# A change to a kernel

A Trainium2 kernel in raw Bass. Each change is traced through the code before it is run; then its result is given, and at the end why.

## The inputs

From the reference program:

~~~python
D_MODEL = 1024
BATCH = 1
SEQ = 512
DEPTH = 2
D_FF = 2816
N_MOD = 9
SSD_INNER = 1024
SSD_HEADDIM = 64
SSD_HEADS = SSD_INNER // SSD_HEADDIM
SSD_GROUPS = 2
SSD_STATE = 128
SSD_CONV = 5
SSD_CHUNK = 128
CONV_CH = SSD_INNER + 2 * SSD_GROUPS * SSD_STATE
MLA_HEADS = 8
QK_NOPE = 128
QK_ROPE = 64
V_DIM = 128
Q_LORA = 512
KV_LORA = 256
ATTN_WIDTH = MLA_HEADS * V_DIM
Q_BLOCK = 128
ROPE_THETA = 10000.0
IN_SPLITS = (SSD_INNER, CONV_CH, 2 * SSD_HEADS, Q_LORA, KV_LORA + QK_ROPE)
IN_COLS = sum(IN_SPLITS)
MIX_WIDTH = SSD_INNER + ATTN_WIDTH
EPS = 1e-6
kernel_name = 'hybrid_ssd_mla_macaron_encoder'
~~~

The reference program's inputs, by name, type and shape:

~~~text
x: float32 [1, 512, 1024]
c: float32 [1, 1024]
positions: int32 [1, 512]
ada_w: float32 [2, 1024, 9216]
ada_b: float32 [2, 9216]
norm_g: float32 [2, 3, 1024]
ffn_w_gate: float32 [2, 2, 1024, 2816]
ffn_w_up: float32 [2, 2, 1024, 2816]
ffn_w_down: float32 [2, 2, 2816, 1024]
w_in: float32 [2, 1024, 3424]
conv_w: float32 [2, 5, 1536]
conv_b: float32 [2, 1536]
dt_bias: float32 [2, 2, 16]
a_log: float32 [2, 2, 16]
d_skip: float32 [2, 16]
ssd_norm_g: float32 [2, 1024]
q_norm_g: float32 [2, 512]
w_q_b: float32 [2, 512, 1536]
kv_norm_g: float32 [2, 256]
w_kv_b: float32 [2, 256, 2048]
attn_norm_g: float32 [2, 1024]
w_out: float32 [2, 2048, 1024]
final_norm_g: float32 [1024]
~~~

## The kernel

This version passes the check below. Parts that the changes do not touch are left out, as marked.

~~~python
from contextlib import ExitStack
import numpy as np
import concourse.bass as bass
from concourse import mybir
F32 = mybir.dt.float32
F32R = mybir.dt.float32r
I32 = mybir.dt.int32
ACT = mybir.ActivationFunctionType
ALU = mybir.AluOpType
AXX = mybir.AxisListType.X
P = 128
DEPTH = 2
SEQ = 512
DM = 1024
DFF = 2816
KC = DM // P
FC = DFF // P
TC = SEQ // P
# ... lines 19 to 22 left out
KSZ = 5
CCH = (DM + 2 * GRP * NST) // P
MH = 8
NOPE, ROPE, VD = 128, 64, 128
QL, KVL = 512, 256
QC, KVC = QL // P, KVL // P
EPS = 1e-6
SOFT = 4 * TC
ATT_SCALE = float(NOPE + ROPE) ** -0.5
THETA = 10000.0
ITEM = 8 * P
# ... lines 34 to 36 left out
MX_ITEMS = 1 + CCH + 8 + QC + KVC + 1 + KC + 2 * 5 + KC
FF_ITEMS = UP_ITEMS + DN_ITEMS
NI = 2 * FF_ITEMS + MX_ITEMS
assert NI % 2 == 0 and FF_ITEMS % 2 == 0
TR = [0, 1] + list(range(4, CCH))
I_DT, I_CONV, I_Z = 0, 1, 1 + CCH
I_QA = I_Z + 8
I_KV = I_QA + QC
I_KR = I_KV + KVC
I_OS = I_KR + 1
I_MLA = I_OS + KC
I_OA = I_MLA + 10
P_CW = 0
P_CB = P_CW + CCH * KSZ
P_NG = P_CB + CCH
P_SG = P_NG + 3 * KC
P_QG = P_SG + KC
P_KG = P_QG + QC
P_AG = P_KG + KVC
P_AB = P_AG + KC
P_DB = P_AB + 72
# ... lines 58 to 64 stand in the diff
C1 = 6.28125
C2 = float(np.array([np.array([TWO_PI - C1], np.float32).view(np.int32)[0] & -4096], np.int32).view(np.float32)[0])
C3 = float(TWO_PI - C1 - C2)
ROUND = 1.5 * 2.0 ** 23
PI_IN = 3.1415925
class Signal:
    def __init__(self, sem, per, first=0):
        self.sem, self.per, self.first = sem, per, first
    def at(self, layer, n):
        return layer * self.per + (self.first + n)
# ... lines 75 to 81 left out
def build_trunk(nc, xT, cT, pos, invf, consts, params, finalg, w_up, w_dn, w_mx, w_ada, out):
# ... lines 83 to 85 left out
    def at(name, shape, dt, off):
        return nc.alloc_sbuf_tensor_at(name, shape, dt, offset=off)
# ... lines 88 to 96 left out
    hH = sb("h_hi", [P, KC, SEQ], F32R)
    hL = sb("h_lo", [P, KC, SEQ], F32R)
    raw = [sb(f"w_raw{j}", [P, ITEM]) for j in range(2)]
    wH = [sb(f"w_hi{j}", [P, ITEM], F32R) for j in range(2)]
    wL = [sb(f"w_lo{j}", [P, ITEM], F32R) for j in range(2)]
# ... lines 102 to 105 left out
    par = sb("par", [P, NPAR])
    fing = sb("fing", [P, KC])
    mod = sb("mod", [P, 3, 3, KC])
# ... lines 109 to 114 left out
    stat = sb("norm_stat", [P, 2, 2, TC])
# ... lines 116 to 118 left out
    R0 = top[0]
    K = 1024
# ... lines 121 to 126 left out
    sq = at("scaled", [P, KC, SEQ], F32, R0)
    rawq = at("q_kv_raw", [P, 7, SEQ], F32, R0)
# ... lines 129 to 153 left out
    ofm = at("att_out", [P, MH, SEQ], F32, R0)
    qaH = at("qa_hi", [P, QC, SEQ], F32R, R0 + 16 * K)
    qaL = at("qa_lo", [P, QC, SEQ], F32R, R0 + 24 * K)
    ckH = at("ckv_hi", [P, KVC, SEQ], F32R, R0 + 32 * K)
    ckL = at("ckv_lo", [P, KVC, SEQ], F32R, R0 + 36 * K)
    krH = at("kr_hi", [P, SEQ], F32R, R0 + 40 * K)
    krL = at("kr_lo", [P, SEQ], F32R, R0 + 42 * K)
    kH = at("k_hi", [P, 4, SEQ], F32R, H0)
    kL = at("k_lo", [P, 4, SEQ], F32R, H0 + 8 * K)
    vH = at("v_hi", [P, TC, 4 * VD], F32R, H0 + 16 * K)
    vL = at("v_lo", [P, TC, 4 * VD], F32R, H0 + 24 * K)
    qnH = at("qn_hi", [P, 4, SEQ], F32R, R0 + 60 * K)
# ... lines 166 to 171 stand in the diff
    ptL = at("pT_lo", [P, TC, SEQ], F32R, A0 + 8 * K)
    lsq = at("lora_sq", [P, 6, SEQ], F32, A0)
    pr = at("probs", [P, 4, SEQ], F32, A0 + 16 * K)
# ... lines 175 to 181 left out
    ps = ctx.enter_context(nc.psum_tensor("banks", [P, 8, SEQ], F32))
    cs_dram = nc.dram_tensor("cs_rows_dram", (2, HEADS, SEQ), F32, kind="Internal").ap()
    def sem(name, per=0, first=0):
        return Signal(ctx.enter_context(nc.semaphore(name)), per, first)
# ... lines 186 to 190 left out
    w_used = sem("w_used", NI, 2)
# ... lines 192 to 204 left out
    x_new = sem("x_new", 4 * KC, 2)
# ... lines 206 to 218 left out
    v_step = sem("v_step", DVE_STEPS)
# ... lines 220 to 259 left out
    l_sq = sem("lora_sq_done", 6)
    l_sum = sem("lora_sum", 2)
    l_ms = sem("lora_ms", 2)
    l_rs = sem("lora_rstd", 2)
    l_row = sem("lora_row", 2)
# ... lines 265 to 272 left out
    k_hi = sem("k_hi_done", MH)
    k_lo = sem("k_lo_done", MH)
    v_hi = sem("v_hi_done", 2 * TC)
    v_lo = sem("v_lo_done", 2 * TC)
    qn_hi = sem("qn_hi_done", MH)
    qn_lo = sem("qn_lo_done", MH)
    s_mm = sem("scores_mm", MH * TC)
    s_mx = sem("scores_max", MH * TC)
    s_ex = sem("probs_exp", MH * TC)
    s_nm = sem("probs_done", MH * TC)
    p_tr = sem("probs_T", MH * TC)
    p_hi = sem("pT_hi_done", MH * TC)
    p_lo = sem("pT_lo_done", MH * TC)
    o_mm = sem("o_mm", MH)
    o_ev = sem("o_done", MH)
    a_sq = sem("att_sq_done", MH)
    a_add = sem("att_sq_added", MH - 1)
    a_sum = sem("att_sum", 1)
# ... lines 291 to 297 stand in the diff
    f_ms = sem("f_ms")
    f_rs = sem("f_rs")
    f_row = sem("f_row")
# ... lines 301 to 311 left out
    def _(sp):
# ... lines 313 to 331 left out
        with sp.Fori(0, DEPTH) as l:
            sp.wait_ge(x_new.sem, x_new.at(l, 0))
            sp.wait_ge(go.sem, 1)
            sp.dma_start(par[:, :], rows(params[bass.ds(l, 1), :, :])).then_inc(par_land.sem, 16)
            def item(n, src):
                sp.wait_ge(w_lo.sem, w_lo.at(l, n - 1))
                sp.wait_ge(go.sem, 1)
                slot = n % 2 if isinstance(n, int) else item.slot
                sp.dma_start(raw[slot][:, :], rows(src)).then_inc(w_land[slot].sem, 16)
            def ffn(j, first):
                up = l * (2 * UP_ITEMS) + j * UP_ITEMS
                dn = l * (2 * DN_ITEMS) + j * DN_ITEMS
                def up_items(i):
                    for q in range(4):
                        item.slot = q % 2
                        item(i * 4 + (first + q), w_up[bass.ds(up + i * 4 + q, 1), :, :])
                group = l * 3 + 1 if j == 0 else l * -3 + 3
                with sp.Fori(0, 8) as i:
                    up_items(i)
                    if j:
                        sp.wait_ge(x_new.sem, x_new.at(l, 3 * KC))
# ... lines 353 to 374 left out
    def _(gp):
# ... lines 376 to 380 left out
        for c in range(1, KC):
# ... lines 382 to 384 left out
            gp.tensor_tensor(sqs[:, :], sqs[:, :], ms[:, :], ALU.add).then_inc(sq_add.sem, 1)
        with gp.Fori(0, DEPTH) as l:
            def lo(n, slot):
                gp.wait_ge(w_hi.sem, w_hi.at(l, n + 1))
                gp.tensor_tensor(wL[slot][:, :], raw[slot][:, :], wH[slot][:, :],
                                 ALU.subtract).then_inc(w_lo.sem, 1)
            def zero(n_mod, n_x):
                gp.wait_ge(mod_sum.sem, mod_sum.at(l, n_mod))
                if n_x is not None:
                    gp.wait_ge(x_new.sem, x_new.at(l, n_x))
# ... lines 395 to 422 left out
            def y_lo_part(c):
                for b in range(2):
                    gp.wait_ge(y_hi.sem, y_hi.at(l, 2 * c + b + 1))
                    put = (slice(None), slice(4 * b, 4 * b + 4), slice(c * P, (c + 1) * P))
                    gp.tensor_tensor(hL[put], yt[:, :, :], hH[put],
                                     ALU.subtract).then_inc(y_lo.sem, 1)
# ... lines 429 to 447 left out
            def square_heads(hg):
                for h in range(4 * hg, 4 * hg + 4):
                    gp.wait_ge(o_ev.sem, o_ev.at(l, h + 1))
                    first = asum if h == 0 else asq
# ... lines 452 to 454 left out
                    if h:
                        gp.tensor_tensor(asum[:, :], asum[:, :], asq[:, :],
                                         ALU.add).then_inc(a_add.sem, 1)
                        gp.wait_ge(a_add.sem, a_add.at(l, h))
# ... lines 459 to 469 left out
    def _(act):
# ... lines 471 to 476 left out
        with act.Fori(0, DEPTH) as l:
            def hi(n, slot, nth):
                act.wait_ge(w_land[slot].sem, w_land[slot].at(l, nth * 16))
                act.wait_ge(w_used.sem, w_used.at(l, n - 1))
                act.activation(wH[slot][:, :], raw[slot][:, :], ACT.Copy).then_inc(w_hi.sem, 1)
            def root(dst, src, inverse, n, done):
                act.wait_ge(inverse.sem, inverse.at(l, n))
                act.activation(dst, src, ACT.Sqrt).then_inc(done.sem, 1)
            def norm(n):
                root(stat[:, 0, 1, :], stat[:, 0, 0, :], ms_done, n + 1, rstd_done)
                for c in range(KC):
                    act.wait_ge(u_done.sem, u_done.at(l, n * KC + c + 1))
                    act.activation(hH[:, c, :], sq[:, c, :], ACT.Identity,
                                   bias=mod[:, n, 0, c:c + 1]).then_inc(h_hi.sem, 1)
            def ffn(j, first):
# ... lines 492 to 494 left out
                with act.Fori(0, FC // 2) as i:
                    for s in range(2):
                        n, nth = i * 4 + (first + 2 * s + 2), i * 2 + (first // 2 + s + 2)
                        hi(n, 0, nth)
                        act.wait_ge(w_used.sem, w_used.at(l, i * 4 + (first + 2 * s + 1)))
# ... lines 500 to 503 left out
                        act.activation(ffH[:, bass.ds(i * 2 + s, 1), :].rearrange("p a n -> p (a n)"),
                                       prod[s][:, :], ACT.Copy).then_inc(ff_hi.sem, 1)
# ... lines 506 to 510 left out
            def ahead(n):
                while issued[0] <= n:
                    m = FF_ITEMS + issued[0]
                    hi(m, m % 2, m // 2 + 1)
                    issued[0] += 1
            def used(n):
                ahead(n + 1)
                act.wait_ge(w_used.sem, w_used.at(l, FF_ITEMS + n + 1))
# ... lines 519 to 521 left out
            act.activation(dtf[:, :], ps[0:2 * HEADS, 4, :], ACT.Copy).then_inc(dt_cp.sem, 1)
            for s in range(CCH + 2):
                if s < CCH:
# ... lines 525 to 527 left out
                    act.activation(cbuf[:, s % 2, :], ps[:, s % 2, :], ACT.Identity,
                                   bias=par[:, P_CB + s:P_CB + s + 1],
                                   scale=par[:, P_CW + s * KSZ + 2:P_CW + s * KSZ + 3]
                                   ).then_inc(cen.sem, 1)
                if s == 3:
                    act.wait_ge(d_abs.sem, d_abs.at(l, 1))
                    act.activation(sab, sab, ACT.Exp, scale=-1.0).then_inc(d_exp.sem, 1)
# ... lines 535 to 541 left out
                if s - 2 in TR:
# ... lines 543 to 546 left out
                    act.activation(dst, ps[:, 2 + c % 2, :].rearrange("p (t n) -> p t n", t=TC),
                                   ACT.Copy).then_inc(tev.sem, 1)
            ahead(I_Z + 1)
# ... lines 550 to 572 left out
            for q in range(7):
                if q == 5:
                    ahead(I_QA + q + 1)
                    load_rows(1, 0)
                used(I_QA + q)
                act.activation(rawq[:, q, :], ps[:, 2 + q % 2, :], ACT.Copy).then_inc(q_ev.sem, 1)
            ahead(I_OS + 1)
            for c in range(TC):
# ... lines 581 to 583 left out
                if c == TC - 2:
                    for q in range(6):
                        act.activation(lsq[:, q, :], rawq[:, q, :], ACT.Square
                                       ).then_inc(l_sq.sem, 1)
                act.wait_ge(y_raw.sem, y_raw.at(l, c + 1))
                for g in range(GRP):
                    act.activation(yt2[:, g * SEQ:(g + 1) * SEQ], yb[:, g * SEQ:(g + 1) * SEQ],
                                   ACT.Square, accum_out=ssq[:, g:g + 1]).then_inc(y_sq.sem, 1)
                root(ssq[:, 4:6], ssq[:, 2:4], y_ms, c + 1, y_rs)
                if c + 1 < TC:
# ... lines 594 to 602 stand in the diff
                                   ACT.Copy).then_inc(y_hi.sem, 1)
            def rope_in(r, src):
                if r:
                    act.wait_ge(rp_lo.sem, rp_lo.at(l, r))
                act.activation(rt[0][:, :], src, ACT.Copy).then_inc(rp_in.sem, 1)
            def rope_hi(r, dst):
                act.wait_ge(rp_out.sem, rp_out.at(l, r + 1))
                act.activation(dst, rt[0][:, :], ACT.Copy).then_inc(rp_hi.sem, 1)
            def rope(r, src, dst, item):
# ... lines 612 to 626 stand in the diff
                for h in range(4):
                    act.activation(kH[:, h, :], ps[:, h, :], ACT.Copy).then_inc(k_hi.sem, 1)
                used(i0 + 1)
                for t in range(TC):
                    act.activation(vH[:, t, :], ps[:, 4 + t, :], ACT.Copy).then_inc(v_hi.sem, 1)
                used(i0 + 2)
                rope(1 + 2 * hg, ps[:, 0, :], qrH[:, 0, :], i0 + 4)
                used(i0 + 3)
                for h in range(2):
                    act.activation(qnH[:, h, :], ps[:, 3 + h, :], ACT.Copy).then_inc(qn_hi.sem, 1)
                rope_in(2 + 2 * hg, ps[:, 1, :])
                used(i0 + 4)
                for h in range(2, 4):
                    act.activation(qnH[:, h, :], ps[:, 3 + h, :], ACT.Copy).then_inc(qn_hi.sem, 1)
                rope_hi(2 + 2 * hg, qrH[:, 1, :])
                ahead(i0 + 6)
                for s in range(SOFT + 4):
                    n = SOFT * hg + s
                    if s > 3 and (s - 3) % TC == 0:
# ... lines 646 to 651 stand in the diff
                        act.wait_ge(p_tr.sem, p_tr.at(l, m + 1))
                        act.activation(ptH[:, :, t * P:(t + 1) * P],
                                       ps[:, 6 + m % 2, :].rearrange("p (k n) -> p k n", k=TC),
                                       ACT.Copy).then_inc(p_hi.sem, 1)
                    if s < SOFT:
                        act.wait_ge(s_mx.sem, s_mx.at(l, n + 1))
                        if n >= 4:
                            act.wait_ge(p_tr.sem, p_tr.at(l, n - 3))
# ... lines 660 to 669 stand in the diff
        act.activation(stat[:, 0, 1, :], stat[:, 0, 0, :], ACT.Sqrt).then_inc(f_rs.sem, 1)
    @block.vector
    def _(dve):
        dve.sem_inc(prod_done.sem, 2)
# ... lines 674 to 682 left out
        def ada_piece(m, scalar, landed, own, piece=ada_in):
            for sig, n in (landed, own):
                dve.wait_ge(sig.sem, n)
            dve.scalar_tensor_tensor(acc[:, m, :], piece[:, m, :], scalar, acc[:, m, :],
                                     ALU.mult, ALU.add).then_inc(ada_done.sem, 1)
        for k in range(KC):
# ... lines 689 to 692 left out
            if k == 1:
# ... lines 694 to 696 left out
                pro(dve.tensor_scalar(kk[:, :], ang[:, :], 1.0 / TWO_PI, ROUND, ALU.mult, ALU.add))
                pro(dve.tensor_scalar(kk[:, :], kk[:, :], -ROUND, None, ALU.add))
                for part in (C1, C2, C3):
                    pro(dve.scalar_tensor_tensor(ang[:, :], kk[:, :], -part, ang[:, :],
                                                 ALU.mult, ALU.add))
                pro(dve.tensor_scalar(tmp[:, :], ang[:, :], np.pi / 2, None, ALU.add))
                pro(dve.tensor_scalar(kk[:, :], tmp[:, :], np.pi, -TWO_PI, ALU.is_gt, ALU.mult))
                pro(dve.tensor_tensor(tmp[:, :], tmp[:, :], kk[:, :], ALU.add))
# ... lines 705 to 708 left out
        dve.sem_inc(x_new.sem, 2)
        with dve.Fori(0, DEPTH) as l:
            do = Chain(dve, v_step, l)
            def modulation(g):
                dve.wait_ge(mod_sum.sem, mod_sum.at(l, g + 1))
                flat = mod[:, g, :, :].rearrange("p a c -> p (a c)")
                do(dve.tensor_tensor(flat, ps[:, 7, 0:ADA_Q],
                                     par[:, P_AB + g * ADA_Q:P_AB + (g + 1) * ADA_Q], ALU.add))
                do(dve.scalar_tensor_tensor(mod[:, g, 1, :], mod[:, g, 1, :], 1.0,
                                            par[:, P_NG + g * KC:P_NG + (g + 1) * KC],
                                            ALU.add, ALU.mult))
                if g != 1:
                    do(dve.tensor_scalar(mod[:, g, 2, :], mod[:, g, 2, :], 0.5, None, ALU.mult))
            def mean(which, bank, n, done):
                dst = stat[:, which, 0, :]
                do(dve.tensor_scalar(dst, ps[:, bank, 0:TC], 1.0 / n, EPS, ALU.mult, ALU.add))
                dve.reciprocal(dst, dst).then_inc(done.sem, 1)
# ... lines 726 to 740 left out
            def residual(d, gate, bank):
                dst = x[:, bass.ds(d, 1), :].rearrange("p a n -> p (a n)")
                dve.scalar_tensor_tensor(dst, ps[:, bank, :], gate, dst,
                                         ALU.mult, ALU.add).then_inc(x_new.sem, 1)
            def square(d, n, new):
                src = x[:, bass.ds(d, 1), :].rearrange("p a n -> p (a n)")
                dve.wait_ge(x_new.sem, x_new.at(l, new))
# ... lines 748 to 750 left out
                dve.tensor_tensor(sqs[:, :], sqs[:, :], ms[:, :], ALU.add).then_inc(sq_add.sem, 1)
            def up_chunks(i, j, first):
                for s in range(2):
                    dve.wait_ge(sg_done.sem, sg_done.at(l, i * 2 + (FC * j + s + 1)))
                    dve.wait_ge(w_used.sem, w_used.at(l, i * 4 + (first + 2 * s + 2)))
# ... lines 756 to 758 left out
                for s in range(2):
                    dve.wait_ge(ff_hi.sem, ff_hi.at(l, i * 2 + (FC * j + s + 1)))
                    ff = bass.ds(i * 2 + s, 1)
                    dve.tensor_tensor(ffL[:, ff, :].rearrange("p a n -> p (a n)"), prod[s][:, :],
                                      ffH[:, ff, :].rearrange("p a n -> p (a n)"),
                                      ALU.subtract).then_inc(ff_lo.sem, 1)
            def ffn(j, first):
# ... lines 766 to 788 left out
                with dve.Fori(0, KC // 2) as i:
                    for q in range(6):
# ... lines 791 to 795 left out
                        if q % 3 == 2:
                            d = i * 2 + q // 3
                            dve.wait_ge(w_used.sem,
# ... lines 799 to 816 left out
            def softplus_end():
# ... lines 818 to 828 left out
                for d in range(2):
                    ea = sea[:, d * HEADS:(d + 1) * HEADS].unsqueeze(1).to_broadcast([P, TC, HEADS])
                    last = dve.scalar_tensor_tensor(adv[:, d, :, :], dtv[:, d, :, :], -1.0, ea,
# ... lines 832 to 877 left out
            def add_state(dst, src, d, c, n):
# ... lines 879 to 883 left out
                dve.tensor_tensor(dst, dst, bank2(0), ALU.add).then_inc(st_up.sem, 1)
# ... lines 885 to 887 left out
            def differences(c, d):
# ... lines 889 to 891 left out
                do(dve.tensor_tensor(dec[:, d, :, :], dec[:, d, :, :], at_s, ALU.subtract))
# ... lines 893 to 911 left out
            def off_parts(c):
# ... lines 913 to 916 left out
                for d, dst in zip(dirs, (yt2, yb)):
                    ins = dve.tensor_tensor(heads(dst[:, :]), heads(bank2(2 + 2 * d)),
                                            per_head(vdec, d, c), ALU.mult)
                    if len(dirs) == 2:
                        do(ins)
                if len(dirs) == 2:
                    ins = dve.tensor_tensor(yt2[:, :], yt2[:, :], yb[:, :], ALU.add)
                ins.then_inc(off_rd.sem, 1)
                dve.wait_ge(off_rd.sem, off_rd.at(l, c + 1))
            def y_features(c, b):
# ... lines 927 to 929 left out
                gain = par[:, P_SG + 4 * b:P_SG + 4 * b + 4].unsqueeze(2).to_broadcast([P, 4, P])
# ... lines 931 to 933 left out
            for c in range(TC):
                off_parts(c)
                dve.wait_ge(yd_mm.sem, yd_mm.at(l, 2 * c + 2))
                dve.tensor_tensor(yb[:, :], bank2(0), yt2[:, :], ALU.add).then_inc(part_rd.sem, 1)
# ... lines 938 to 940 left out
                    masked(c + 1, 0)
                dve.wait_ge(y_sq.sem, y_sq.at(l, 2 * c + 2))
                do(dve.tensor_scalar(ssq[:, 2:4], ssq[:, 0:2], 1.0 / SEQ, EPS, ALU.mult, ALU.add))
# ... lines 944 to 954 stand in the diff
                    dve.tensor_scalar(half, half, ssq[:, 4 + g:5 + g], None,
                                      ALU.mult).then_inc(y_nm.sem, 1)
                if c + 1 < TC:
                    masked(c + 1, 1)
                y_features(c, 0)
# ... lines 960 to 965 stand in the diff
                                         x[:, d, :], ALU.mult, ALU.add).then_inc(x_new.sem, 1)
            def scaled(src, gain, row, n, sig_u, sig_hi, sig_lo, dsts, count):
                def lo(c):
                    dve.wait_ge(sig_hi.sem, sig_hi.at(l, c + 1))
                    h, lo_ = dsts(c)
                    dve.tensor_tensor(lo_, src[:, c, :], h, ALU.subtract).then_inc(sig_lo.sem, 1)
                for c in range(n, n + count):
                    dve.scalar_tensor_tensor(src[:, c, :], src[:, c, :], gain(c), row,
                                             ALU.mult, ALU.mult).then_inc(sig_u.sem, 1)
                    if c > n:
                        lo(c - 1)
                lo(n + count - 1)
            def rope(r, dstH, dstL):
                dve.wait_ge(rp_mm.sem, rp_mm.at(l, r + 1))
                if r:
                    dve.wait_ge(rp_lo.sem, rp_lo.at(l, r))
                do(dve.tensor_tensor(rt[1][:, :], ps[:, 2, :], sinT[:, :], ALU.mult))
                do(dve.tensor_tensor(rt[0][:, :], rt[0][:, :], cosT[:, :], ALU.mult))
                dve.tensor_tensor(rt[0][:, :], rt[0][:, :], rt[1][:, :],
                                  ALU.add).then_inc(rp_out.sem, 1)
                dve.wait_ge(rp_hi.sem, rp_hi.at(l, r + 1))
# ... lines 987 to 1001 stand in the diff
                    dve.wait_ge(k_hi.sem, k_hi.at(l, 4 * hg + h + 1))
                    dve.tensor_tensor(kL[:, h, :], ps[:, h, :], kH[:, h, :],
                                      ALU.subtract).then_inc(k_lo.sem, 1)
                for t in range(TC):
                    dve.wait_ge(v_hi.sem, v_hi.at(l, 4 * hg + t + 1))
                    dve.tensor_tensor(vL[:, t, :], ps[:, 4 + t, :], vH[:, t, :],
                                      ALU.subtract).then_inc(v_lo.sem, 1)
                rope(1 + 2 * hg, qrH[:, 0, :], qrL[:, 0, :])
                for h in range(4):
                    dve.wait_ge(qn_hi.sem, qn_hi.at(l, 4 * hg + h + 1))
# ... lines 1012 to 1018 stand in the diff
                        dve.wait_ge(s_mm.sem, s_mm.at(l, n + 1))
                        if n >= 4:
                            dve.wait_ge(s_nm.sem, s_nm.at(l, n - 3))
# ... lines 1022 to 1027 stand in the diff
                        dve.wait_ge(s_ex.sem, s_ex.at(l, m + 1))
# ... lines 1029 to 1035 stand in the diff
                        dve.wait_ge(p_hi.sem, p_hi.at(l, m + 1))
                        dve.tensor_tensor(ptL[put],
                                          ps[:, 6 + m % 2, :].rearrange("p (k n) -> p k n", k=TC),
                                          ptH[put], ALU.subtract).then_inc(p_lo.sem, 1)
# ... lines 1040 to 1050 stand in the diff
        dve.wait_ge(f_sum.sem, 1)
        dve.tensor_scalar(stat[:, 0, 0, :], ps[:, 6, 0:TC], 1.0 / DM, EPS,
                          ALU.mult, ALU.add).then_inc(p_step.sem, 1)
        dve.wait_ge(p_step.sem, PRO_ANGLES + 1)
        dve.reciprocal(stat[:, 0, 0, :], stat[:, 0, 0, :]).then_inc(f_ms.sem, 1)
# ... lines 1056 to 1060 left out
    def _(pe):
        pe.sem_inc(w_used.sem, 2)
        pe.wait_ge(pos_land.sem, 64)
        def three(dst, aH, aL, bH, bL, first, last):
            pe.matmul(dst, aH, bH, start=first, stop=False)
            pe.matmul(dst, aH, bL, start=False, stop=False)
            return pe.matmul(dst, aL, bH, start=False, stop=last)
        def token_sums(bank, srcs):
            for t in range(TC):
                for k, src in enumerate(srcs):
                    last = pe.matmul(ps[:, bank, t:t + 1], src[:, t * P:(t + 1) * P], ones[:, 0:1],
                                     start=(k == 0), stop=(k == len(srcs) - 1))
            return last
        def token_row(bank, which):
            for t in range(TC):
                last = pe.matmul(ps[:, bank, t * P:(t + 1) * P],
                                 stat[:, which, 1, t:t + 1].to_broadcast([P, P]), ident,
                                 start=True, stop=True)
            return last
        with pe.Fori(0, DEPTH) as l:
# ... lines 1081 to 1087 left out
            def sum_squares(n):
                pe.wait_ge(sq_add.sem, sq_add.at(l, n * KC))
                token_sums(6, [sqs[:, :]]).then_inc(n_sum.sem, 1)
                pe.wait_ge(rstd_done.sem, rstd_done.at(l, n + 1))
                token_row(6, 0).then_inc(n_row.sem, 1)
            def blocks(dst, slot, n, rhsH, rhsL, k0=0, last=KC, width=P, off=0,
                       arrive=None):
                for b in range(n):
                    if arrive is not None:
                        pe.wait_ge(arrive[0].sem, arrive[0].at(l, arrive[1] + b + 1))
                    w = slice(b * width + off, b * width + off + P)
                    k = k0 + b
                    end = three(dst, wH[slot][:, w], wL[slot][:, w], rhsH[:, k, :], rhsL[:, k, :],
                                k == 0, k == last - 1)
                return end
            def ffn(j, first):
# ... lines 1104 to 1107 left out
                with pe.Fori(0, FC // 2) as i:
                    for s in range(2):
                        for q in range(2):
                            free = sg_done if q == 0 else prod_done
                            pe.wait_ge(free.sem, free.at(l, i * 2 + (FC * j + s - 1)))
                            pe.wait_ge(w_lo.sem, w_lo.at(l, i * 4 + (first + 2 * s + q + 1)))
                            blocks(ps[:, 2 * q + s, :], q, KC, hH, hL,
                                   arrive=None if s or q else (h_lo, 2 * j * KC)).then_inc(w_used.sem, 1)
# ... lines 1116 to 1118 left out
                with pe.Fori(0, KC // 2) as i:
                    for q in range(6):
                        s, part = divmod(q, DN_PER)
                        if part == 0:
                            pe.wait_ge(x_new.sem, x_new.at(l, i * 2 + (3 * KC * j + s - 1)))
                        pe.wait_ge(w_lo.sem, w_lo.at(l, i * 6 + (first + UP_ITEMS + q + 1)))
                        n = min(8, FC - 8 * part)
                        pe.wait_ge(ff_lo.sem, ff_lo.at(l, FC * j + 8 * part + n))
                        blocks(ps[:, 4 + s, :], q % 2, n, ffH, ffL, 8 * part,
                               FC).then_inc(w_used.sem, 1)
            ffn(0, 0)
            f = FF_ITEMS
            def ready(n):
                pe.wait_ge(w_lo.sem, w_lo.at(l, f + n + 1))
                return n % 2
            mod_vectors(2)
            sum_squares(1)
            slot = ready(I_DT)
# ... lines 1137 to 1141 left out
            last.then_inc(w_used.sem, 1)
            for s in range(CCH + 2):
                if s < CCH:
                    if s >= 2:
                        pe.wait_ge(conv.sem, conv.at(l, s - 1))
                    slot = ready(I_CONV + s)
                    blocks(ps[:, s % 2, :], slot, KC, hH, hL).then_inc(w_used.sem, 1)
# ... lines 1149 to 1195 left out
            for z in range(2):
                for q in range(4):
                    slot = ready(I_Z + 4 * z + q)
# ... lines 1199 to 1207 left out
                    last.then_inc(w_used.sem, 1)
# ... lines 1209 to 1213 left out
            def off_diagonal(c):
                tok = slice(c * P, (c + 1) * P)
                if c:
                    pe.wait_ge(off_rd.sem, off_rd.at(l, c))
                for d in range(2):
                    if c == (TC - 1 if d else 0):
                        continue
                    src = sbk[:, c, :] if d else sf[c - 1][:, :]
                    for g in range(GRP):
                        last = pe.matmul(ps[:, 2 + 2 * d + g, :], cfm[:, g, tok],
                                         src[:, g * SEQ:(g + 1) * SEQ], start=True, stop=True)
                last.then_inc(off_mm.sem, 1)
                if c:
                    pe.wait_ge(part_rd.sem, part_rd.at(l, c))
                pe.wait_ge(skip_x.sem, skip_x.at(l, c + 1))
                for g in range(GRP):
                    pe.matmul(ps[:, g, :], ident, xw[:, g * SEQ:(g + 1) * SEQ],
                              start=True, stop=False)
            def diagonal(c, d):
                pe.wait_ge(x_dt.sem, x_dt.at(l, 2 * c + d + 1))
                pe.wait_ge(m_ok.sem, m_ok.at(l, 2 * c + d + 1))
                for h in range(HEADS):
                    g, col = divmod(h * HD, SEQ)
                    last = pe.matmul(ps[:, g, col:col + HD], dec[:, d, h, :],
                                     xdt[:, d, h * HD:(h + 1) * HD],
                                     start=False, stop=(h % 8 == 7 and d == 1))
                last.then_inc(yd_mm.sem, 1)
            def transposed(c):
                pe.wait_ge(y_nm.sem, y_nm.at(l, 2 * c + 2))
                if c:
                    pe.wait_ge(y_f.sem, y_f.at(l, 2 * c))
                for b in range(2):
                    for k in range(4):
                        col = (4 * b + k) * P
                        last = pe.transpose(ps[:, 6 + b, k * P:(k + 1) * P], yb[:, col:col + P],
                                            ident)
                    last.then_inc(y_tr.sem, 1)
            pe.wait_ge(cb_ok.sem, cb_ok.at(l, 1))
            for q in range(7):
                if q >= 2:
                    pe.wait_ge(q_ev.sem, q_ev.at(l, q - 1))
                slot = ready(I_QA + q)
                blocks(ps[:, 2 + q % 2, :], slot, KC, hH, hL).then_inc(w_used.sem, 1)
# ... lines 1257 to 1259 left out
                if q == 4:
                    pe.wait_ge(st_up.sem, st_up.at(l, 6))
                    pe.wait_ge(z_ev.sem, z_ev.at(l, 2 * TC))
                    off_diagonal(0)
# ... lines 1264 to 1299 stand in the diff
                    w = slice((k * 4 + h) * P, (k * 4 + h + 1) * P)
                    last = three(ps[:, h, :], wH[slot][:, w], wL[slot][:, w],
                                 ckH[:, k, :], ckL[:, k, :], k == 0, k == KVC - 1)
                return last
# ... lines 1304 to 1310 stand in the diff
                    ready(i0)
                    for h in range(4):
                        last = keys(0, h)
                last.then_inc(w_used.sem, 1)
                slot = ready(i0 + 1)
                if hg == 0:
                    pe.wait_ge(x_new.sem, x_new.at(l, 2 * KC))
                for t in range(TC):
                    tok = slice(t * P, (t + 1) * P)
                    for k in range(KVC):
                        w = slice(k * SEQ, (k + 1) * SEQ)
                        last = three(ps[:, 4 + t, :], ckH[:, k, tok], ckL[:, k, tok],
                                     wH[slot][:, w], wL[slot][:, w], k == 0, k == KVC - 1)
                last.then_inc(w_used.sem, 1)
                pe.wait_ge(k_lo.sem, k_lo.at(l, 4 * hg + 4))
                slot = ready(i0 + 2)
                for p in range(2):
                    last = blocks(ps[:, p, :], slot, QC, qaH, qaL, last=QC, width=2 * P, off=p * P)
                last.then_inc(w_used.sem, 1)
                pe.wait_ge(v_lo.sem, v_lo.at(l, 4 * hg + 4))
                for p in range(2):
                    slot = ready(i0 + 3 + p)
                    for h in range(2):
                        last = blocks(ps[:, 3 + 2 * p + h, :], slot, QC, qaH, qaL, last=QC,
                                      width=2 * P, off=h * P)
                    last.then_inc(w_used.sem, 1)
                    rotate(1 + 2 * hg + p)
                pe.wait_ge(rp_lo.sem, rp_lo.at(l, 2 + 2 * hg))
                pe.wait_ge(qn_lo.sem, qn_lo.at(l, 4 * hg + 4))
                for s in range(SOFT + 4):
                    n = SOFT * hg + s
                    if s == 2:
                        pe.wait_ge(rp_lo.sem, rp_lo.at(l, 3 + 2 * hg))
                    if hg == 0 and s == SOFT:
                        ready(i0 + 5)
                        for h in range(2):
                            keys(1, h)
                    if hg == 0 and s == SOFT + 1:
                        pe.wait_ge(s_ex.sem, s_ex.at(l, SOFT))
                        keys(1, 3)
                    if s < SOFT:
                        h, t = divmod(s, TC)
                        tok = slice(t * P, (t + 1) * P)
                        bank = ps[:, 3 + n % 3, :]
                        if n >= 3:
                            pe.wait_ge(s_ex.sem, s_ex.at(l, n - 2))
                        three(bank, qnH[:, h, tok], qnL[:, h, tok], kH[:, h, :], kL[:, h, :],
                              True, False)
# ... lines 1359 to 1369 stand in the diff
                                         ptH[:, k, :], ptL[:, k, :], k == 0, k == TC - 1)
                        last.then_inc(o_mm.sem, 1)
                    if 3 <= s < SOFT + 3:
                        m = n - 3
                        pe.wait_ge(s_nm.sem, s_nm.at(l, m + 1))
                        if m >= 2:
                            pe.wait_ge(p_lo.sem, p_lo.at(l, m - 1))
                        for k in range(TC):
# ... lines 1378 to 1388 stand in the diff
        pe.wait_ge(f_rs.sem, 1)
        token_row(6, 0).then_inc(f_row.sem, 1)
def chunks(v, n):
# ... lines 1392 to 1399 left out
def up_items(g, u):
    out = []
    for f in range(FC):
        for w in (g, u):
            out.append(blocks_of(w, slice(f * P, (f + 1) * P)))
    return out
def down_items(w):
    out = []
    for d in range(KC):
        b = blocks_of(w, slice(d * P, (d + 1) * P))
        out += [padded(b[:, q * ITEM:(q + 1) * ITEM]) for q in range(DN_PER)]
    return out
def mixer_items(w_in, w_q, w_kv, w_out):
# ... lines 1413 to 1415 left out
    kv0 = qa0 + QL
    items = [padded(blocks_of(w_in, slice(dt0, dt0 + 2 * HEADS)))]
    for c in list(range(KC, CCH)) + list(range(KC)):
        items.append(blocks_of(w_in, slice(xbc0 + c * P, xbc0 + (c + 1) * P)))
    for z in range(2):
        b = blocks_of(w_in, slice(z * SEQ, (z + 1) * SEQ))
        items += [b[:, q * ITEM:(q + 1) * ITEM] for q in range(4)]
    for c in range(QC):
        items.append(blocks_of(w_in, slice(qa0 + c * P, qa0 + (c + 1) * P)))
    for c in range(KVC):
        items.append(blocks_of(w_in, slice(kv0 + c * P, kv0 + (c + 1) * P)))
    kr = np.arange(kv0 + KVL, kv0 + KVL + ROPE)
    items.append(blocks_of(w_in, np.concatenate([kr, kr])))
    for d in range(KC):
        items.append(blocks_of(w_out[:DM], slice(d * P, (d + 1) * P)))
    for hg in range(2):
        hs = range(4 * hg, 4 * hg + 4)
# ... lines 1433 to 1443 left out
def kernel(**inputs):
# ... lines 1445 to 1450 left out
    for m in range(P):
        first = m % ROPE < ROPE // 2
# ... lines 1453 to 1495 left out
~~~

## The check

Each version is built for the chip and then run in the instruction-level simulator with its race detector on. The run must end, and the outputs must be finite and agree with the reference within bounds. A version can fail by a data race, a semaphore race, a deadlock, NaN or inf, wrong values, a read of memory that it has not written, or a refusal by the build. The simulator fills memory that was never written with NaN and refuses most reads of bytes that still belong to an earlier tile. The race detector takes semaphore waits and drains, with what follows from them, as order. Queue order serves between TensorE's matmuls and transposes, except in the row-tile case below; on another engine it does not order a compute instruction's write after an earlier compute instruction's read, whatever the distance. It also counts as data races, when nothing orders them, two engines on one PSUM bank and 32-partition quadrant, reads included; two matmuls from different row tiles of one tiling mode into one bank and quadrant; and two Pool instructions in which different Q7 cores both read or both write the same 16 partitions, the cores being counted from each operand's start partition. A wait on an engine's compute instruction covers its earlier compute instructions. Most reads of SBUF or PSUM bytes last written under another tensor's name are refused, padding included.

## Change 1, to the kernel above

~~~diff
--- before.py
+++ after.py
@@ -58,7 +58,7 @@
 P_AL = P_DB + 2 * HEADS
 P_DS = P_AL + 2 * HEADS
 NPAR = P_DS + HEADS
-DVE_STEPS = 171
+DVE_STEPS = 180
 ADA_Q = 24
 PRO_ANGLES = 12
 TWO_PI = 2 * np.pi
@@ -166,6 +166,11 @@
     qnL = at("qn_lo", [P, 4, SEQ], F32R, R0 + 68 * K)
     qrH = at("qr_hi", [P, 2, SEQ], F32R, R0 + 76 * K)
     qrL = at("qr_lo", [P, 2, SEQ], F32R, R0 + 80 * K)
+    oH = at("o_hi_012", [P, 3, SEQ], F32R, R0 + 48 * K), at("o_hi_3", [P, 1, SEQ], F32R, R0 + 84 * K), \
+        at("o_hi_4567", [P, 4, SEQ], F32R, R0 + 16 * K)
+    oL = at("o_lo_012", [P, 3, SEQ], F32R, R0 + 54 * K), at("o_lo_3", [P, 1, SEQ], F32R, R0 + 86 * K), \
+        at("o_lo_4567", [P, 4, SEQ], F32R, R0 + 24 * K)
+    o_place = [(0, 0), (0, 1), (0, 2), (1, 0), (2, 0), (2, 1), (2, 2), (2, 3)]
     asq = at("att_sq", [P, SEQ], F32, R0 + 44 * K)
     asum = at("att_sq_sum", [P, SEQ], F32, R0 + 46 * K)
     ptH = at("pT_hi", [P, TC, SEQ], F32R, A0)
@@ -291,7 +296,6 @@
     a_ms = sem("att_ms", 1)
     a_rs = sem("att_rstd", 1)
     a_row = sem("att_row", 1)
-    a_u = sem("att_u", MH)
     a_hi = sem("att_hi", MH)
     a_lo = sem("att_lo", MH)
     f_sum = sem("f_sum")
@@ -594,9 +598,6 @@
                     decay_exp(c + 1, 1)
                 if c + 2 < TC:
                     load_rows(c + 2, 0)
-                if c == TC - 1:
-                    for q in range(2):
-                        root(stat[:, q, 1, :], stat[:, q, 0, :], l_ms, q + 1, l_rs)
                 for b in range(2):
                     act.wait_ge(y_f.sem, y_f.at(l, 2 * c + b + 1))
                     act.activation(hH[:, 4 * b:4 * b + 4, c * P:(c + 1) * P], yt[:, :, :],
@@ -612,15 +613,17 @@
                 rope_in(r, src)
                 ahead(item)
                 rope_hi(r, dst)
+            for q in range(2):
+                root(stat[:, 1 - q, 1, :], stat[:, 1 - q, 0, :], l_ms, q + 1, l_rs)
             for c in range(6):
                 if c % 2 == 0:
-                    ahead(I_OS + 2 + c // 2)
+                    ahead(I_OS + 3 + c // 2)
                 act.wait_ge(l_u.sem, l_u.at(l, c + 1))
                 dst = qaH[:, c, :] if c < QC else ckH[:, c - QC, :]
                 act.activation(dst, rawq[:, c, :], ACT.Copy).then_inc(l_hi.sem, 1)
-            ahead(I_OS + 5)
+            ahead(I_OS + 6)
             act.wait_ge(l_lo.sem, l_lo.at(l, 6))
-            rope(0, rawq[:, 6, :], krH[:, :], I_OS + 6)
+            rope(0, rawq[:, 6, :], krH[:, :], I_OS + 7)
             for hg in range(2):
                 i0 = I_MLA + 5 * hg
                 used(i0)
@@ -646,6 +649,9 @@
                         h = (n - 3) // TC - 1
                         act.wait_ge(o_mm.sem, o_mm.at(l, h + 1))
                         act.activation(ofm[:, h, :], ps[:, 2, :], ACT.Copy).then_inc(o_ev.sem, 1)
+                        tile, i = o_place[h]
+                        act.activation(oH[tile][:, i, :], ps[:, 2, :], ACT.Identity,
+                                       scale=par[:, P_AG + h:P_AG + h + 1]).then_inc(a_hi.sem, 1)
                     if 3 <= s < SOFT + 3:
                         m = n - 3
                         t = m % TC
@@ -660,10 +666,8 @@
                         act.activation(pr[:, n % 4, :], ps[:, 3 + n % 3, :], ACT.Exp,
                                        bias=sm[:, n % 4, 1:2], scale=ATT_SCALE,
                                        accum_out=sm[:, n % 4, 2:3]).then_inc(s_ex.sem, 1)
+            ahead(I_OA + 2)
             root(stat[:, 0, 1, :], stat[:, 0, 0, :], a_ms, 1, a_rs)
-            for c in range(MH):
-                act.wait_ge(a_u.sem, a_u.at(l, c + 1))
-                act.activation(hH[:, c, :], ofm[:, c, :], ACT.Copy).then_inc(a_hi.sem, 1)
             ahead(MX_ITEMS - 1)
             ffn(1, FF_ITEMS + MX_ITEMS)
         act.wait_ge(f_ms.sem, 1)
@@ -944,11 +948,6 @@
                 dve.reciprocal(ssq[:, 2:4], ssq[:, 2:4]).then_inc(y_ms.sem, 1)
                 if c + 1 < TC:
                     differences(c + 1, 1)
-                if c + 1 == TC:
-                    dve.wait_ge(l_sum.sem, l_sum.at(l, 1))
-                    mean(0, 4, QL, l_ms)
-                    dve.wait_ge(l_sum.sem, l_sum.at(l, 2))
-                    mean(1, 5, KVL, l_ms)
                 dve.wait_ge(y_rs.sem, y_rs.at(l, c + 1))
                 for g in range(GRP):
                     half = yb[:, g * SEQ:(g + 1) * SEQ]
@@ -960,6 +959,10 @@
                 if c + 2 < TC:
                     differences(c + 2, 0)
                 y_features(c, 1)
+            dve.wait_ge(l_sum.sem, l_sum.at(l, 1))
+            mean(1, 5, KVL, l_ms)
+            dve.wait_ge(l_sum.sem, l_sum.at(l, 2))
+            mean(0, 4, QL, l_ms)
             def mix_residual(first, d, bank):
                 dve.wait_ge(w_used.sem, w_used.at(l, f + first + d + 1))
                 dve.scalar_tensor_tensor(x[:, d, :], ps[:, bank + d % 2, :], mod[:, 1, 2, d:d + 1],
@@ -987,15 +990,15 @@
                 dve.tensor_tensor(dstL, rt[0][:, :], dstH, ALU.subtract).then_inc(rp_lo.sem, 1)
             for d in range(KC):
                 mix_residual(I_OS, d, 6)
-                if d < 2:
-                    dve.wait_ge(l_row.sem, l_row.at(l, 1))
-                    scaled(rawq, lambda c: par[:, P_QG + c:P_QG + c + 1], ps[:, 4, :], 2 * d,
+                if d in (1, 2):
+                    dve.wait_ge(l_row.sem, l_row.at(l, 2))
+                    scaled(rawq, lambda c: par[:, P_QG + c:P_QG + c + 1], ps[:, 4, :], 2 * d - 2,
                            l_u, l_hi, l_lo, lambda c: (qaH[:, c, :], qaL[:, c, :]), 2)
-                if d == 2:
+                if d == 3:
                     dve.wait_ge(l_row.sem, l_row.at(l, 2))
                     scaled(rawq, lambda c: par[:, P_KG + c - QC:P_KG + c - QC + 1], ps[:, 5, :], QC,
                            l_u, l_hi, l_lo, lambda c: (ckH[:, c - QC, :], ckL[:, c - QC, :]), KVC)
-                if d == 4:
+                if d == 5:
                     rope(0, krH[:, :], krL[:, :])
             for hg in range(2):
                 for h in range(4):
@@ -1012,7 +1015,7 @@
                     dve.tensor_tensor(qnL[:, h, :], ps[:, 3 + h, :], qnH[:, h, :],
                                       ALU.subtract).then_inc(qn_lo.sem, 1)
                 rope(2 + 2 * hg, qrH[:, 1, :], qrL[:, 1, :])
-                for s in range(SOFT + 3):
+                for s in range(SOFT + 4):
                     n = SOFT * hg + s
                     if s < SOFT:
                         st = sm[:, n % 4, :]
@@ -1022,6 +1025,13 @@
                         do(dve.reduce_max(st[:, 0:1], ps[:, 3 + n % 3, :], AXX))
                         dve.tensor_scalar(st[:, 1:2], st[:, 0:1], -ATT_SCALE, None,
                                           ALU.mult).then_inc(s_mx.sem, 1)
+                    if s > 3 and (s - 3) % TC == 0:
+                        h = (n - 3) // TC - 1
+                        tile, i = o_place[h]
+                        dve.wait_ge(a_hi.sem, a_hi.at(l, h + 1))
+                        dve.scalar_tensor_tensor(oL[tile][:, i, :], ofm[:, h, :],
+                                                 par[:, P_AG + h:P_AG + h + 1], oH[tile][:, i, :],
+                                                 ALU.mult, ALU.subtract).then_inc(a_lo.sem, 1)
                     if 1 <= s < SOFT + 1:
                         m = n - 1
                         st = sm[:, m % 4, :]
@@ -1029,7 +1039,7 @@
                         do(dve.reciprocal(st[:, 3:4], st[:, 2:3]))
                         dve.tensor_scalar(pr[:, m % 4, :], pr[:, m % 4, :], st[:, 3:4], None,
                                           ALU.mult).then_inc(s_nm.sem, 1)
-                    if s >= 3:
+                    if 3 <= s < SOFT + 3:
                         m = n - 3
                         t = m % TC
                         put = (slice(None), slice(None), slice(t * P, (t + 1) * P))
@@ -1040,11 +1050,13 @@
             dve.wait_ge(a_sum.sem, a_sum.at(l, 1))
             mean(0, 6, DM, a_ms)
             dve.wait_ge(a_row.sem, a_row.at(l, 1))
-            scaled(ofm, lambda c: par[:, P_AG + c:P_AG + c + 1], ps[:, 6, :], 0, a_u, a_hi, a_lo,
-                   lambda c: (hH[:, c, :], hL[:, c, :]), MH)
+            do(dve.tensor_copy(pr[:, 2, :], ps[:, 6, :]))
             do(dve.memset(sqs[:, :], 0.0))
             for d in range(KC):
-                mix_residual(I_OA, d, 4)
+                dve.wait_ge(w_used.sem, w_used.at(l, f + I_OA + d + 1))
+                do(dve.tensor_tensor(pr[:, d % 2, :], ps[:, 3 + d % 3, :], pr[:, 2, :], ALU.mult))
+                dve.scalar_tensor_tensor(x[:, d, :], pr[:, d % 2, :], mod[:, 1, 2, d:d + 1], x[:, d, :],
+                                         ALU.mult, ALU.add).then_inc(x_new.sem, 1)
                 square(d, 1, 2 * KC + d + 1)
             ffn(1, FF_ITEMS + MX_ITEMS)
             assert do.n == DVE_STEPS, do.n
@@ -1264,36 +1276,40 @@
                     diagonal(0, 0)
                     diagonal(0, 1)
             pe.wait_ge(q_ev.sem, q_ev.at(l, 7))
-            for c in range(TC):
-                if c + 1 < TC:
-                    off_diagonal(c + 1)
-                    diagonal(c + 1, 0)
-                    transposed(c)
-                    diagonal(c + 1, 1)
-                else:
-                    pe.wait_ge(l_sq.sem, l_sq.at(l, 6))
-                    token_sums(4, [lsq[:, q, :] for q in range(QC)]).then_inc(l_sum.sem, 1)
-                    token_sums(5, [lsq[:, QC + q, :] for q in range(KVC)]).then_inc(l_sum.sem, 1)
-                    transposed(c)
-                    for q in range(2):
-                        pe.wait_ge(l_rs.sem, l_rs.at(l, q + 1))
-                        token_row(4 + q, q).then_inc(l_row.sem, 1)
+            for c in range(TC - 1):
+                off_diagonal(c + 1)
+                diagonal(c + 1, 0)
+                transposed(c)
+                diagonal(c + 1, 1)
+            pe.wait_ge(l_sq.sem, l_sq.at(l, 6))
+            token_sums(5, [lsq[:, QC + q, :] for q in range(KVC)]).then_inc(l_sum.sem, 1)
+            transposed(TC - 1)
+            token_sums(4, [lsq[:, q, :] for q in range(QC)]).then_inc(l_sum.sem, 1)
             def rotate(r):
                 pe.wait_ge(rp_in.sem, rp_in.at(l, r + 1))
                 pe.matmul(ps[:, 2, :], perm, rt[0][:, :], start=True, stop=True
                           ).then_inc(rp_mm.sem, 1)
-            def out_half(first, new, bank, arrive=None):
-                for d in range(KC):
-                    pe.wait_ge(x_new.sem, x_new.at(l, new + d - 1))
-                    slot = ready(first + d)
-                    blocks(ps[:, bank + d % 2, :], slot, KC, hH, hL,
-                           arrive=None if d else arrive).then_inc(w_used.sem, 1)
-                    if first == I_OS and d == 4:
-                        rotate(0)
             pe.wait_ge(y_lo.sem, y_lo.at(l, 2 * TC))
-            out_half(I_OS, KC, 6)
+            for d in range(KC):
+                pe.wait_ge(x_new.sem, x_new.at(l, KC + d - 1))
+                slot = ready(I_OS + d)
+                blocks(ps[:, 6 + d % 2, :], slot, KC, hH, hL).then_inc(w_used.sem, 1)
+                if d == 0:
+                    for q in range(2):
+                        pe.wait_ge(l_rs.sem, l_rs.at(l, q + 1))
+                        token_row(5 - q, 1 - q).then_inc(l_row.sem, 1)
+                if d == 5:
+                    rotate(0)
             pe.wait_ge(l_lo.sem, l_lo.at(l, 6))
             pe.wait_ge(rp_lo.sem, rp_lo.at(l, 1))
+            def out_heads(d, h0, h1):
+                slot = (I_OA + d) % 2
+                for h in range(h0, h1):
+                    tile, i = o_place[h]
+                    w = slice(h * P, (h + 1) * P)
+                    last = three(ps[:, 3 + d % 3, :], wH[slot][:, w], wL[slot][:, w],
+                                 oH[tile][:, i, :], oL[tile][:, i, :], h == 0, h == MH - 1)
+                return last
             def keys(hg, h):
                 slot = (I_MLA + 5 * hg) % 2
                 for k in range(KVC):
@@ -1304,7 +1320,7 @@
             for hg in range(2):
                 i0 = I_MLA + 5 * hg
                 if hg:
-                    pe.wait_ge(o_ev.sem, o_ev.at(l, 4))
+                    pe.wait_ge(a_hi.sem, a_hi.at(l, 4))
                     pe.wait_ge(p_lo.sem, p_lo.at(l, SOFT))
                     last = keys(1, 2)
                 else:
@@ -1359,11 +1375,16 @@
                         r = slice((h % 2) * ROPE, (h % 2 + 1) * ROPE)
                         three(bank, qrH[r, h // 2, tok], qrL[r, h // 2, tok], krH[r, :],
                               krL[r, :], False, True).then_inc(s_mm.sem, 1)
+                    if hg and s == SOFT + 3:
+                        pe.wait_ge(a_lo.sem, a_lo.at(l, MH - 1))
+                        pe.wait_ge(s_ex.sem, s_ex.at(l, 2 * SOFT))
+                        ready(I_OA)
+                        out_heads(0, 0, MH - 1)
                     if s > 3 and (s - 3) % TC == 0:
                         h = (n - 3) // TC - 1
                         pe.wait_ge(p_lo.sem, p_lo.at(l, n - 3))
                         if h:
-                            pe.wait_ge(o_ev.sem, o_ev.at(l, h))
+                            pe.wait_ge(a_hi.sem, a_hi.at(l, h))
                         col = slice((h % 4) * VD, (h % 4 + 1) * VD)
                         for k in range(TC):
                             last = three(ps[:, 2, :], vH[:, k, col], vL[:, k, col],
@@ -1378,11 +1399,19 @@
                             last = pe.transpose(ps[:, 6 + m % 2, k * P:(k + 1) * P],
                                                 pr[:, m % 4, k * P:(k + 1) * P], ident)
                         last.then_inc(p_tr.sem, 1)
-            pe.wait_ge(a_add.sem, a_add.at(l, MH - 1))
-            token_sums(6, [asum[:, :]]).then_inc(a_sum.sem, 1)
-            pe.wait_ge(a_rs.sem, a_rs.at(l, 1))
-            token_row(6, 0).then_inc(a_row.sem, 1)
-            out_half(I_OA, 2 * KC, 4, (a_lo, 0))
+            for d in range(KC):
+                if d:
+                    ready(I_OA + d)
+                if d >= 3:
+                    pe.wait_ge(x_new.sem, x_new.at(l, 2 * KC + d - 2))
+                pe.wait_ge(a_lo.sem, a_lo.at(l, MH))
+                out_heads(d, 0 if d else MH - 1, MH).then_inc(w_used.sem, 1)
+                if d == 0:
+                    pe.wait_ge(a_add.sem, a_add.at(l, MH - 1))
+                    token_sums(6, [asum[:, :]]).then_inc(a_sum.sem, 1)
+                if d == 1:
+                    pe.wait_ge(a_rs.sem, a_rs.at(l, 1))
+                    token_row(6, 0).then_inc(a_row.sem, 1)
             ffn(1, FF_ITEMS + MX_ITEMS)
         pe.wait_ge(sq_add.sem, sq_add.at(DEPTH, 0))
         token_sums(6, [sqs[:, :]]).then_inc(f_sum.sem, 1)
~~~

### Trace

1. The hunks in order.
- `DVE_STEPS` goes 171 → 180.
- New SBUF tensors: `oH`/`oL` at R0+48K (3 heads), R0+84K (1), R0+16K (4), and lo at 54K, 86K, 24K. `o_place` maps heads to them.
- Semaphore `att_u` is removed.
- ACT: the `l_ms` roots move after the chunk loop, with the order swapped; `ahead` depths rise by one; a second read of bank 2 writes `oH` and increments `a_hi`; the `ofm`→`hH` copies go.
- DVE: the `l_sum` means move after the loop and swap; the `scaled` calls sit one `d` later; `oL` is produced in the head loop; the final phase copies bank 6 to `pr[:, 2]` and multiplies banks 3–5 by that row.
- PE: `l_sum` is reordered; the `l_row` rows follow d=0; `out_heads` uses banks 3+d%3; the waits on `o_ev` become `a_hi`.

2. DVE step count. Removed: no `do` goes with `scaled`, and both `mean` calls persist with one `do` each. Added: `do(tensor_copy)` is 1, and the loop adds one `do` per d, which is 8. Together 9, and 171+9=180. The assert closes.

3. Overlap of the new tiles, byte by byte. A [P,1,512] F32R row is 2 KiB. `oH[0]` covers 48–54K, `oL[0]` 54–60K, `qn_hi` starts at 60K. `qrH` is 76–80K, `qrL` 80–84K, `oH[1]` 84–86K, `oL[1]` 86–88K. `oH[2]` is 16–24K, exactly `qaH`; `oL[2]` is 24–32K, exactly `qaL`. `ofm` is 0–16K, `asq` 44–46K, `asum` 46–48K. Nothing live in attention overlaps 48–60K among the printed tensors. Tensors in the left-out lines (129–153) may lie there, from the SSD phase; their uses end before `y_lo` and the attention. Whether R0+88K still fits is not printed; A0 and H0 are left out.

4. When is `qaH` dead before head 4 overwrites it? `qaH` is last read by PE in the hg=1 query blocks at items i0+2..i0+4. ACT writes `oH[2]` for h=4 at hg=1, s=7, after `used(i0 + 4)` and after `o_mm` of 5. Both follow those matmuls. DVE writes `oL[2]` after `a_hi` at 5, which follows on ACT. DVE's own earlier writes of `qaL` are covered by `l_lo` on PE. Closed.
For the next layer, `rawq` covers 0–14K and `qaH` is written by ACT after PE's out items, which ACT passes through `w_used` in `ffn(1)`. Closed.

5. `o_hi` h 0–3, first writes. ACT writes `oH[0]` at 48K at hg=0, s=7 after `o_mm`, which is far past the SSD readers. Layer 1's SSD writers follow layer 0's FFN, which follows all `out_heads`. Closed.

6. Bank 2 readers. For each head ACT reads bank 2 twice: `ofm` (`o_ev`), then `oH` (`a_hi`). PE's next write, head h, now waits `a_hi.at(l, h)`. Head 4 is issued at hg=1, s=7, after `a_hi` 4 at the start of hg=1. Before that, `keys(1, 2)` writes bank 2 after `a_hi` 4. At hg=0, s=SOFT and SOFT+1, keys(1,0), keys(1,1), keys(1,3) write banks 0, 1 and 3. `rotate` writes bank 2 after `rp_in`, and `kH[:, 2]` reads of it precede through `k_lo`. Does DVE ever read bank 2 in the head loop? No: `oL` is made from `ofm` and `oH` in SBUF. Closed.

7. `oL` arithmetic: (`ofm` × gain) − `oH`, with `oH` = gain·o rounded. Operands are three SBUF reads plus a pointer scalar, all starting at partition 0. `a_hi` covers ACT's earlier write of `ofm`. Norm gain per feature before, token rstd after the projection: linear, since rstd depends on the token only. Values agree.

8. Does DVE waiting on `a_hi` create a cycle? Take hg=0, s=7. PE order at s=7: scores for n=7 (needs `s_ex` 5), then o-head 0, needing `p_lo.at(l, 4)`, then the transposes for m=4.
DVE at s=7: scores max for n=7, then waits `a_hi` 1, then m=6 normalise, then `p_lo` for m=4. `p_lo` 4 was DVE's s=6 (m=3). So PE's head 0 can proceed, with no dependence on DVE's s=7 remainder.
ACT at s=7: `o_mm` 1, `oH`, then p_hi m=4 (needs `p_tr` 5), then exp. DVE at s=7 needs `s_mm` 8, which PE issues before head 0. `s_nm` 4 is DVE's own. ACT's earlier s=6 exp n=6 needs `s_mx` 7 from DVE s=6 and `p_tr` 3. Fine.
PE's transposes at m=4 need `s_nm` 5, DVE s=5. Good.
Last: s=SOFT+3=19. DVE now runs to s=19, n=19 for hg=0: h=(16)//4−1=3, waits `a_hi` 4. ACT's s=19 needs `o_mm` 4; PE's head 3 at s=19 needs `p_lo` 16, DVE s=18. Closed. For hg=1, s=19: n=35, h=7, `o_place` (2,3).

9. PE at hg=1, s=19 before head 7: waits `a_lo` 7. DVE's a_lo for h=6 is at s=15, so it is already on its way. `s_ex` 32 is ACT's exp at s=15. `ready(I_OA)` needs `w_lo` of item I_OA, hence `hi(I_OA)` on ACT. I_OA = I_MLA+10; with hg=1, i0+5 = I_OA. ACT ran `ahead(i0 + 6)` before the head loop, so I_OA and I_OA+1 are requested there. `hi(n)` waits `w_used` n−1, i.e. item n−2 used. `ahead(i0+6)` needs item i0+4 used: done. Closed.
For hg=0, the item i0+5 slot and its later `used(I_MLA + 5)` are unchanged; `last = keys(1, 2)` posts its `w_used`.

10. Banks 3–5 in `out_heads`. d=0 writes bank 3 at s=19; scores n=30 (bank 3) was read by exp, `s_ex` 31, and DVE's reduce_max preceded the exp. n=31 lies in bank 4, `s_ex` 32. Are the two accumulations interrupted? Between d=0's h 0..6 and h=7 come head 7 in bank 2 and transposes only for s<19; row sums go to bank 6. Bank 3 sees nothing else. `start` is k only at h==0, and `three` gives `first`, `last` per head. Good.
d=1 bank 4, d=2 bank 5: n=31 and n=29, all covered by `s_ex` 32.
d=3 reuses bank 3: waits `x_new.at(l, 2·KC + d − 2)` = 2KC+1, meaning d=0's residual done, and that follows the multiply's bank read. d=7 waits 2KC+5, i.e. d=4 in bank 4. Right. Is `x_new` count 2KC after the first mixing half? Earlier `KC + d` counting agrees with `square(d, 1, 2 * KC + d + 1)`. Good.

11. Deadlock in the closing phase. PE: d=0 h=7 needs `a_lo` 8, DVE s=19 fine. Then the sums need `a_add` 7. d=1 needs `ready(I_OA+1)`, whose `hi` was already issued by `ahead(i0 + 6)`. Then PE waits `a_rs`. ACT: `ahead(I_OA + 2)` needs `w_used` for I_OA (PE d=0 posts it), then root needs `a_ms` from DVE, which needs `a_sum` after d=0. PE d=1 needs only I_OA+1. `a_rs` arrives, `a_row` is posted, d=2 uses I_OA+2. Then ACT `ahead(MX_ITEMS − 1)` needs I_OA+1 used onward. d=3 needs x_new, DVE after `a_row`. No cycle.
`token_sums(6)`: bank 6's last readers are p_hi/p_lo for m=30 (30%2=0): PE waited `p_lo` 32 at head 7. Closed. `token_row(6)` after `a_rs` follows DVE's mean read. 

12. DVE `pr[:, 2, :]` copy from bank 6: `pr` slot 2 was last read by PE's transposes, m=30; DVE waited `p_hi` 32 on its own queue, which follows `p_tr`. `pr[:, 0/1]` likewise. `pr[:, d % 2]` at d=2 is rewritten after d=0's STT read it; a DVE write after an earlier read, same engine, needs an order. `square(d, …)` waits `x_new` at 2KC+d+1, which is the STT's increment. Closed. The `do` chain orders the multiply before the STT, and copy before the multiply. `tensor_tensor` has one PSUM input. Bank 6 is next written by `sum_squares(2)` or similar after `sq_add`, which follows. `ffn(1)` PE writes banks 0–3 and up: bank 3 is ps[2q+s], q=1,s=1; last out reader of bank 3 is d=6, and the FFN's h comes from `norm` after `square` of all d. Bank 4/5 down matmuls come later, after the same `norm`. Closed.

13. Now the LoRA move. PE: after `transposed(2)` and diagonal(3,1), waits `l_sq` 6; ACT issues squares at c=TC−2=2. `token_sums(5)` writes bank 5 before `transposed(3)`. Is bank 5 free? `off_diagonal(3)` wrote banks 2,3 for d=0; d=1 at c=3 is skipped, so bank 4,5 last came from off_diagonal(2), whose reads give `off_rd` 3, awaited in off_diagonal(3). Bank 4 likewise. Good.
DVE after the loop: `l_sum` 1 → mean(1, 5, KVL) ; `l_sum` 2 → mean(0, 4, QL). Matches sums 5 then 4. ACT: q=0 root on stat[:,1], q=1 on stat[:,0]. PE: q=0 `token_row(5, 1)`, q=1 `token_row(4, 0)`. Consistent. PE overwrites bank 5 after `l_rs`, following the mean's read.
Cycle? PE out item d=0 needs `y_lo` 8, from GpSimd after `y_hi` by ACT after `y_f`; DVE's `y_features(3, 1)` precedes the means. ACT's `y_hi` precedes the roots. d=0 needs `ready(I_OS)`, `ahead(I_OS + 1)` done. Then l_rs. Fine.

14. DVE: d=0 residual waits `w_used` I_OS. d=1 residual needs PE d=1, which needs `x_new` KC+0 and I_OS+1. Then `scaled` chunk 0,1 needs `l_hi` from ACT. ACT: roots, c=0 `ahead(I_OS+3)`: hi(I_OS+3) needs I_OS+1 used; PE d=1 done. c=2 `ahead(I_OS+4)` needs I_OS+2 used; PE d=2 needs x_new KC+1, DVE d=1's residual, issued before scaled. DVE d=2 residual waits that. c=4 `ahead(I_OS+5)` needs I_OS+3 used, and DVE d=3's residual waits it. Then `ahead(I_OS+6)` needs I_OS+4 used, PE d=4 needs x_new d=3, posted before scaled d=3. `l_lo` 6, rope: rope_in, then `ahead(I_OS+7)` needs I_OS+5 used: PE d=5 needs x_new of d=4, posted; `rotate(0)` after d=5 needs `rp_in` 1, which ACT posts before `ahead`. DVE d=5: residual, then rope. rope_hi after. Closed.
`rotate(0)` writes bank 2, free since off_parts. Final d=6, 7 need I_OS+6, +7: requested. `used(I_MLA)` follows.

15. WAR of ACT on `stat`: `root` writes stat[:, q, 1], earlier readers PE's token_row in earlier phases, ordered through `w_used`. Last root a_rs writes stat[:, 0, 1], read by `token_row(4, 0)`, long past.
GpSimd's `square_heads` reads `ofm` gated by `o_ev`; `sq_add` loops unchanged. Next layer's overwrite of `ofm` by `rawq`/`sq` (DVE/ACT): in the same layer's `ffn(1)`, `sq` covers R0+0–16K, written in `norm`; GpSimd's `ofm` reads ended by `a_add` 7, awaited by PE, then `a_sum`. DVE's own `oL` reads of `ofm` and `oH`: covered by PE's `a_lo` 8 and `w_used`.

16. `a_hi` counts: 8 per layer, ACT only; `a_lo` 8, DVE only. `l_sum`, `l_row` hold 2. The former `hH` and `hL` writes vanish, so `kH` in H0 (possibly aliasing h) faces no new writer. F32R outputs from ACT Identity and DVE are rounded by the writer, and matmul pairs are all F32R. Forecast: no fault found. The riskiest access is `oH[2]` over `qaH`, closed by `used(i0 + 4)`; the left-out base addresses and GpSimd lines leave some doubt.

Verdict before the run: it passes the check (chance of passing: 77 in 100).

### Result

The version passed the check.

## Why change 1 passed

A near version failed with a data race:

~~~text
PsumBankConflict: PSUM bank conflict (core 0): DVE READ(banks) and the earlier Activation READ(banks) both use PSUM bank 2, partitions 0-31, and nothing orders them: the earlier instruction is Activation instruction #312 and engine DVE is only synchronized with Activation instructions through #311.
Prior Instruction I-2143 : ACT Activation out=[dt.float32@att_out_101_set:[[4096, 128], [1, 512]]] in=[dt.float32@banks_set+1024:[[4096, 128], [1, 512]], 0, 1, 0] func=ActivationFunctionType.Copy  update:S[o_done]++1
[cut]
~~~

From that version to this one:

~~~diff
--- before.py
+++ after.py
@@ -649,8 +649,8 @@
                         h = (n - 3) // TC - 1
                         act.wait_ge(o_mm.sem, o_mm.at(l, h + 1))
+                        act.activation(ofm[:, h, :], ps[:, 2, :], ACT.Copy).then_inc(o_ev.sem, 1)
                         tile, i = o_place[h]
                         act.activation(oH[tile][:, i, :], ps[:, 2, :], ACT.Identity,
                                        scale=par[:, P_AG + h:P_AG + h + 1]).then_inc(a_hi.sem, 1)
-                        act.activation(ofm[:, h, :], ps[:, 2, :], ACT.Copy).then_inc(o_ev.sem, 1)
                     if 3 <= s < SOFT + 3:
                         m = n - 3
@@ -1030,5 +1030,5 @@
                         tile, i = o_place[h]
                         dve.wait_ge(a_hi.sem, a_hi.at(l, h + 1))
-                        dve.scalar_tensor_tensor(oL[tile][:, i, :], ps[:, 2, :],
+                        dve.scalar_tensor_tensor(oL[tile][:, i, :], ofm[:, h, :],
                                                  par[:, P_AG + h:P_AG + h + 1], oH[tile][:, i, :],
                                                  ALU.mult, ALU.subtract).then_inc(a_lo.sem, 1)
@@ -1321,5 +1321,5 @@
                 i0 = I_MLA + 5 * hg
                 if hg:
-                    pe.wait_ge(o_ev.sem, o_ev.at(l, 4))
+                    pe.wait_ge(a_hi.sem, a_hi.at(l, 4))
                     pe.wait_ge(p_lo.sem, p_lo.at(l, SOFT))
                     last = keys(1, 2)
@@ -1385,6 +1385,5 @@
                         pe.wait_ge(p_lo.sem, p_lo.at(l, n - 3))
                         if h:
-                            pe.wait_ge(o_ev.sem, o_ev.at(l, h))
-                            pe.wait_ge(a_lo.sem, a_lo.at(l, h))
+                            pe.wait_ge(a_hi.sem, a_hi.at(l, h))
                         col = slice((h % 4) * VD, (h % 4 + 1) * VD)
                         for k in range(TC):
~~~

The tightest place is PSUM bank 2, where each head's output is evacuated. ACT reads it twice: `act.activation(ofm[:, h, :], ps[:, 2, :], ACT.Copy)`, then the `ACT.Identity` that increments `a_hi`. DVE waits `a_hi.at(l, h + 1)` and forms `oL[tile][:, i, :]` from `ofm[:, h, :]`, so in this step it leaves bank 2 alone.

In the near version the `Copy` came second and DVE read `ps[:, 2, :]`. Its `a_hi` wait therefore covered the `Identity` (likely #311) but not the `Copy`, #312. The message names that pair's ACT side, writing `att_out` from the banks tensor and updating `o_done`; the DVE instruction itself is cut off, so `scalar_tensor_tensor` is likely.

Two of the edits between the versions bear on that pair; the others change PE waits. Reading `ofm` removes the DVE read of the bank. Putting the `Copy` first lets the wait on `a_hi` also cover the write of `ofm`, since a wait on an engine's compute instruction covers its earlier compute instructions. Either edit alone was not run.

The deciding rule is the check's bank-and-quadrant rule, reads included. The Trainium skill's PSUM page agrees: ScalarE and VectorE reads of one bank and quadrant at once raise `PSUM_COLLISION`.

On a chip. No chip run of this version is shown, and a pass in the simulator leaves that open.

The trace in hindsight. Steps 6 and 7 decided it: "`oL` is made from `ofm` and `oH` in SBUF" and "`a_hi` covers ACT's earlier write of `ofm`". Step 16 names `oH[2]` over `qaH` as riskiest, while the near failure lay at bank 2.

Step 14 is false: "PE d=2 needs x_new KC+1, DVE d=1's residual". KC+1 increments are reached by the residual of d=0. Likewise d=4 needs that of d=2, not "d=3", and d=5 that of d=3, not "of d=4". The true waits are weaker, so the no-cycle finding stands. Step 7 miscounts: the `scalar_tensor_tensor` has two SBUF tensor inputs, `ofm` and `oH`, plus the pointer scalar, not "three SBUF reads plus a pointer scalar"; its conclusion does not depend on that.

Steps 3, 15 and 16 rested on left-out base addresses or GpSimd lines; the pass settles those doubts for the simulator.

To carry over. When a new consumer waits on one of two back-to-back ACT reads of a PSUM bank, check that the wait covers the later read if the consumer touches that bank, and the earlier one's write if it reads that result.
